# Last batch's `a_six` load split in two with a third `moved` token per trip, and the closing products re-divided between VectorE and TensorE

A Trainium2 kernel in Tile, reviewed for correctness before it was run.

## The reference

~~~python
import numpy as np
def setup_inputs():
    B, N = 8, 2176
    return {
        "a": np.random.randn(B, N, N).astype(np.float32),
        "b": np.random.randn(B, N, N).astype(np.float32),
    }
def reference(a, b):
    prod = np.matmul(a, b)
    traces = np.diagonal(prod, axis1=1, axis2=2).sum(axis=-1)
    return traces.astype(np.float32)
import numpy as _np_drawn
_drawn = setup_inputs
def setup_inputs():
    _np_drawn.random.seed(228853995)
    return _drawn()
~~~

## The kernel before

This version passed the check below.

~~~python
from contextlib import ExitStack
import concourse.bass as bass
import concourse.tile as tile
from concourse import mybir
from concourse._compat import with_exitstack
class Counted:
    def __init__(self, nc, name):
        self.sem, self.count = nc.alloc_semaphore(name), 0
    def by(self, ins, n=1):
        ins.then_inc(self.sem, n)
        self.count += n
        return self.count
@with_exitstack
def tile_matmul_trace_kernel(
    ctx: ExitStack,
    tc: tile.TileContext,
    a: bass.AP,
    b: bass.AP,
    out: bass.AP,
):
    nc = tc.nc
    P = 128
    BATCH, N, N2 = a.shape
    assert N == N2 and N % P == 0
    NT = N // P
    SIX, FIVE = 6, 5
    TWICE = 2 * SIX
    assert TWICE + FIVE == NT
    LAST = BATCH - 1
    bf16 = mybir.dt.bfloat16
    f32 = mybir.dt.float32
    MUL, ADD = mybir.AluOpType.mult, mybir.AluOpType.add
    SLOTS = 3
    HALF = 8 * P
    const = ctx.enter_context(tc.tile_pool(name="const", bufs=1))
    big = ctx.enter_context(tc.tile_pool(name="big", bufs=1))
    psum = ctx.enter_context(tc.tile_pool(name="psum", bufs=1, space=bass.MemoryType.PSUM))
    at = big.tile([P, NT, N], bf16, tag="at")
    a_six = big.tile([P, TWICE, N], bf16, tag="a_six")
    b_six = big.tile([P, TWICE, N], bf16, tag="b_six")
    five = big.tile([P, FIVE, N], bf16, tag="five")
    identity32 = const.tile([P, P], f32, tag="identity32")
    identity16 = const.tile([P, P], bf16, tag="identity16")
    ones = const.tile([P, 1], f32, tag="ones")
    sums = const.tile([P, 2 * LAST], f32, tag="sums")
    late = const.tile([P, 8], f32, tag="late")
    diagonal = const.tile([P, P], bf16, tag="diagonal")
    result = const.tile([P, BATCH], f32, tag="result")
    slots = [psum.tile([P, 8, P], f32, tag=f"aT{k}", name=f"aT{k}") for k in range(SLOTS)]
    trace_ps = psum.tile([P, P], f32, tag="trace")
    total = psum.tile([1, 2 * LAST + 1], f32, tag="total")
    groups = [(0, SIX), (SIX * P, SIX), (TWICE * P, FIVE)]
    def tiles_of(rows, start, m):
        words = rows.bitcast(f32)
        dst = at[:, :, start:start + P * m].rearrange("q v (p r) -> q v p r", r=m)
        pairs, singles = [], []
        for first, bm in groups:
            v = first // P
            if bm % 2 == 0:
                for t in range(bm // 2):
                    pairs.append((v + 2 * t, first // 2 + t, bm // 2))
            else:
                singles += [(v + r, first + r, bm) for r in range(bm)]
        for v, c0, step in pairs:
            yield (
                [(f32, r, words[:, r, c0:c0 + step * (P - 1) + 1:step]) for r in range(m)],
                dst[:, v:v + 2, :, :],
                lambda ps: ps[:, 0:m, :].bitcast(bf16).rearrange("q r (p s) -> q s p r", s=2),
            )
        each = 16 // m
        for at0 in range(0, len(singles), each):
            some = singles[at0:at0 + each]
            yield (
                [
                    (bf16, n * m + r, rows[:, r, c0:c0 + step * (P - 1) + 1:step])
                    for n, (_, c0, step) in enumerate(some) for r in range(m)
                ],
                dst[:, some[0][0]:some[0][0] + len(some), :, :],
                lambda ps, k=len(some): ps.bitcast(bf16).rearrange("q a b -> q (a b)")[
                    :, 0:k * m * P
                ].rearrange("q (n r p) -> q n p r", r=m, p=P),
            )
    six_tiles = [
        t for g in range(2)
        for t in tiles_of(a_six[:, g * SIX:(g + 1) * SIX, :], g * SIX * P, SIX)
    ]
    five_tiles = list(tiles_of(five, TWICE * P, FIVE))
    tiles = five_tiles + six_tiles
    EACH, HEAD = len(tiles), len(five_tiles)
    on_vector = [n for n in range(EACH) if n % 4 == 3]
    on_scalar = [n for n in range(EACH) if n % 4 != 3]
    def flat(t):
        return t.rearrange("p r k -> p (r k)")
    def six(src):
        return src[0:TWICE * P, :].rearrange("(g p r) k -> p g (r k)", g=2, r=SIX)
    def rows_of(src, start, m, r0, r1):
        return src[start:start + P * m, :].rearrange("(p r) k -> p (r k)", r=m)[:, r0 * N:r1 * N]
    by_twos = "p (g r) k -> p g (r k)"
    def last_b(v):
        if v < TWICE:
            return b_six[:, v, :]
        return five[:, v - TWICE, :]
    class Piece:
        def __init__(self, v0, v1, lo=0, hi=N):
            self.v0, self.v1, self.lo, self.hi = v0, v1, lo, hi
            t, base = (b_six, 0) if v0 < TWICE else (five, TWICE)
            start, m = next((s, m) for s, m in groups if s <= v0 * P < s + m * P)
            r0, r1 = v0 - start // P, v1 - start // P
            assert r1 <= m and (v1 - v0 == 1 or (lo, hi) == (0, N))
            self.dst = flat(t[:, v0 - base:v1 - base, :])[:, lo:hi + (v1 - v0 - 1) * N]
            src = b[LAST, start:start + P * m, :].rearrange("(p r) k -> p (r k)", r=m)
            self.src = src[:, r0 * N + lo:(r1 - 1) * N + hi]
    pieces = [
        Piece(TWICE, NT), Piece(0, 6), Piece(6, 8), Piece(8, 9), Piece(9, 10), Piece(10, 11),
        Piece(11, 12, 6 * P, N), Piece(11, 12, 2 * P, 6 * P), Piece(11, 12, 0, 2 * P),
    ]
    shares = [
        (0, N, 0), (0, N, 0), (0, 0, 7), (0, 0, 6), (0, 0, 6), (HALF, N, 2),
        (6 * P, 11 * P, 0), (0, 0, 0), (0, 0, 0),
    ]
    with tc.tile_critical(no_gpsimd_drain=True):
        def counted(name):
            return Counted(nc, name)
        first_row, unread = counted("first_row"), nc.alloc_semaphore("unread")
        d_a6, d_a5, d_b6, d_b5 = (counted(f"load_{x}") for x in ("a6", "a5", "b6", "b5"))
        d_late = [counted(f"late{n}") for n in range(len(pieces))]
        zeros, ready, cast = counted("zeros"), counted("ready"), counted("cast")
        moved, made = nc.alloc_semaphore("moved"), nc.alloc_semaphore("made")
        free = [nc.alloc_semaphore(f"free{k}") for k in range(SLOTS)]
        scalar_done, vector_done = counted("scalar_done"), counted("vector_done")
        product, early, added = counted("product"), counted("early"), counted("added")
        parts, summed, resulted = counted("parts"), counted("summed"), counted("resulted")
        stored, issued = counted("stored"), counted("issued")
        sp = nc.sync
        words = flat(b_six[:, 0:2, :].bitcast(f32))
        first_row.by(sp.dma_start(out=words, in_=rows_of(a[0], TWICE * P, FIVE, 0, 1)), 16)
        for n in range(BATCH):
            if n == 0:
                sp.wait_ge(cast.sem, 2)
            for load in (d_a5, d_a6):
                sp.wait_ge(load.sem, 16 * (n + 1))
                sp.sem_inc(moved)
        gp = nc.gpsimd
        def fetch(count, dst, src):
            count.by(gp.dma_start(out=dst, in_=src), 16)
        for n in range(BATCH):
            if n == 0:
                fetch(d_a5, flat(five[:, 1:, :]), rows_of(a[0], TWICE * P, FIVE, 1, FIVE))
                fetch(d_a6, a_six.rearrange(by_twos, g=2), six(a[0]))
                gp.wait_ge(zeros.sem, 2)
                for t in (identity32, identity16):
                    ready.by(gp.affine_select(
                        out=t, in_=t, compare_op=mybir.AluOpType.not_equal, fill=1.0, base=0,
                        pattern=[[-1, P]], channel_multiplier=1,
                    ))
            else:
                gp.wait_ge(product.sem, 2 * n - 1)
                fetch(d_a5, flat(five), rows_of(a[n], TWICE * P, FIVE, 0, FIVE))
                gp.wait_ge(made, EACH * n)
                fetch(d_a6, a_six.rearrange(by_twos, g=2), six(a[n]))
            gp.wait_ge(made, EACH * n + HEAD)
            if n < LAST:
                fetch(d_b5, flat(five), rows_of(b[n], TWICE * P, FIVE, 0, FIVE))
                if n == 0:
                    gp.wait_ge(cast.sem, 2)
                else:
                    gp.wait_ge(product.sem, 2 * n)
                fetch(d_b6, b_six.rearrange(by_twos, g=2), six(b[n]))
                continue
            for k, piece in enumerate(pieces):
                if k == 1:
                    gp.wait_ge(product.sem, 2 * n)
                fetch(d_late[k], piece.dst, piece.src)
        for _ in range(20):
            gp.sem_inc(unread)
        gp.drain()
        pe = nc.tensor
        pe.wait_ge(ready.sem, 3)
        for k in range(SLOTS):
            pe.sem_inc(free[k])
        with pe.Fori(0, BATCH):
            for n, (moves, _, _) in enumerate(tiles):
                if n in (0, HEAD):
                    pe.wait_ge(moved, 1).then_inc(moved, -1)
                ps = slots[n % SLOTS]
                pe.wait_ge(free[n % SLOTS], 1).then_inc(free[n % SLOTS], -1)
                for dtype, place, src in moves:
                    if dtype == f32:
                        last = pe.transpose(ps[:, place, :], src, identity32)
                    else:
                        ps16 = ps.bitcast(bf16).rearrange("q a b -> q (a b)")
                        last = pe.transpose(ps16[:, place * P:(place + 1) * P], src, identity16)
                last.then_inc(made, 1)
        pe.wait_ge(product.sem, 2 * LAST)
        early.by(pe.matmul(total[:, 0:2 * LAST], ones, sums, start=True, stop=True))
        pe.wait_ge(scalar_done.sem, BATCH)
        pe.wait_ge(vector_done.sem, BATCH)
        work = []
        for k, (piece, (lo, hi, more)) in enumerate(zip(pieces, shares)):
            mine = []
            for v in range(piece.v0, piece.v1):
                row = last_b(v)
                for c in range(piece.lo, piece.hi, P):
                    if not lo <= c < hi:
                        mine.append((k, at[:, v, c:c + P], row[:, c:c + P]))
            work += mine
            if more:
                x = at[:, piece.v1 - 1, :]
                work += [(k, x[:, 0:P], x[:, 0:4 * P])] * more
        waited, real = -1, [w for w in work if w[2].shape[-1] == P]
        for w in work:
            k, x, y = w
            if k != waited:
                pe.wait_ge(d_late[k].sem, 16)
                waited = k
            if y.shape[-1] == P:
                ins = pe.matmul(trace_ps, x, y, start=w is real[0], stop=w is real[-1])
            else:
                pe.matmul(slots[0][:, 0:4, :], x, y, start=True, stop=True)
        added.by(ins)
        middle = N // 2
        act = nc.scalar
        act.wait_ge(first_row.sem, 16)
        cast.by(act.copy(out=five[:, 0, :middle], in_=words[:, :middle]))
        for n in range(BATCH):
            for t in on_scalar:
                _, dst, view = tiles[t]
                if t == on_scalar[0] and n:
                    act.wait_ge(product.sem, 2 * n)
                act.wait_ge(made, EACH * n + t + 1)
                ins = act.copy(out=dst, in_=view(slots[t % SLOTS]))
                if t != on_scalar[-1]:
                    ins.then_inc(free[t % SLOTS], 1)
                else:
                    scalar_done.by(ins)
        dve = nc.vector
        ready.by(dve.memset(ones, 1.0))
        for t in (identity32, identity16):
            zeros.by(dve.memset(t, 0.0))
        dve.wait_ge(first_row.sem, 16)
        cast.by(dve.tensor_copy(out=five[:, 0, middle:], in_=words[:, middle:]))
        def multiply_reduce(x, y, acc, out=None):
            return dve.tensor_tensor_reduce(
                out=x if out is None else out, in0=x, in1=y, scale=1.0, scalar=0.0,
                op0=MUL, op1=ADD, accum_out=acc,
            )
        for n in range(BATCH):
            for t in on_vector:
                _, dst, view = tiles[t]
                if t == on_vector[0] and n:
                    dve.wait_ge(product.sem, 2 * n)
                dve.wait_ge(made, EACH * n + t + 1)
                ins = dve.tensor_copy(out=dst, in_=view(slots[t % SLOTS]))
                if t != on_vector[-1]:
                    ins.then_inc(free[t % SLOTS], 1)
                else:
                    vector_done.by(ins)
            dve.wait_ge(vector_done.sem, n + 1).then_inc(free[on_vector[-1] % SLOTS], 1)
            dve.wait_ge(scalar_done.sem, n + 1).then_inc(free[on_scalar[-1] % SLOTS], 1)
            if n == LAST:
                continue
            for k, (load, t, v0) in enumerate(((d_b5, five, TWICE), (d_b6, b_six, 0))):
                dve.wait_ge(load.sem, 16 * (n + 1))
                product.by(multiply_reduce(
                    flat(at[:, v0:v0 + t.shape[1], :]), flat(t), sums[:, 2 * n + k:2 * n + k + 1],
                ))
        dve.wait_ge(early.sem, 1)
        dve.reduce_sum(
            out=result[:1, 0:LAST],
            in_=total[:, 0:2 * LAST].rearrange("o (b n) -> o b n", n=2),
            axis=mybir.AxisListType.X,
        )
        cols = 0
        for k, (piece, (lo, hi, _)) in enumerate(zip(pieces, shares)):
            if hi > lo:
                dve.wait_ge(d_late[k].sem, 16)
                t, base = (b_six, 0) if piece.v0 < TWICE else (five, TWICE)
                if piece.v1 - piece.v0 > 1:
                    x = flat(at[:, piece.v0:piece.v1, :])
                    y = flat(t[:, piece.v0 - base:piece.v1 - base, :])
                else:
                    x, y = at[:, piece.v0, lo:hi], last_b(piece.v0)[:, lo:hi]
                parts.by(multiply_reduce(x, y, late[:, cols:cols + 1]))
                cols += 1
        dve.wait_ge(added.sem, 1)
        parts.by(multiply_reduce(identity32, trace_ps, late[:, cols:cols + 1], out=diagonal))
        cols += 1
        for c in range(cols):
            pe.wait_ge(parts.sem, c + 1)
            ins = pe.matmul(
                total[:, 2 * LAST:], ones, late[:, c:c + 1], start=c == 0, stop=c == cols - 1,
            )
        summed.by(ins)
        dve.wait_ge(summed.sem, 1)
        resulted.by(dve.tensor_copy(out=result[:1, LAST:], in_=total[:, 2 * LAST:]))
        sp.wait_ge(resulted.sem, 1)
        stored.by(sp.dma_start(
            out=out.rearrange("(a b) -> a b", a=1), in_=result[:1, :],
        ), 16)
        sp.wait_ge(stored.sem, 16)
_INS = ['a', 'b']
_OUTS = [((8,), 'float32')]
def kernel(**inputs):
    import numpy as _np
    import concourse.bacc as _bacc
    import concourse.tile as _tile
    from concourse import mybir as _mybir
    from concourse.bass_utils import run_bass_kernel_spmd as _run
    nc = _bacc.Bacc("TRN2", target_bir_lowering=False, num_devices=1)
    arrays, args = {}, []
    for name in _INS:
        a = _np.ascontiguousarray(inputs[name])
        if a.dtype.kind in "iu":
            a = a.astype(_np.int64)
        arrays[f"in_{name}_dram"] = a
        args.append(nc.dram_tensor(f"in_{name}_dram", a.shape, _mybir.dt.from_np(a.dtype), kind="ExternalInput").ap())
    for i, (shape, dtype) in enumerate(_OUTS):
        dt = _mybir.dt.from_np(_np.dtype(dtype))
        args.append(nc.dram_tensor(f"out_{i}_dram", shape, dt, kind="ExternalOutput").ap())
    with _tile.TileContext(nc) as tc:
        tile_matmul_trace_kernel(tc, *args)
    r = _run(nc, [arrays], core_ids=[0])
    got = tuple(r.results[0][f"out_{i}_dram"] for i in range(len(_OUTS)))
    return got[0]
~~~

## The change

The change shortens the tail after the last batch. The final `a_six` load becomes two DMAs with their own semaphores, so TensorE can transpose the first six row blocks while the second six are still arriving; a third `moved` token at `NECK` carries this. The last batch's products are then rebalanced: VectorE takes half of piece 1 and all of piece 4, and TensorE takes the other half of piece 1. Extra dummy matmuls keep TensorE busy between arrivals.

~~~diff
--- before.py
+++ after.py
@@ -86,8 +86,9 @@
     ]
     five_tiles = list(tiles_of(five, TWICE * P, FIVE))
     tiles = five_tiles + six_tiles
     EACH, HEAD = len(tiles), len(five_tiles)
+    NECK = HEAD + len(six_tiles) // 2
     on_vector = [n for n in range(EACH) if n % 4 == 3]
     on_scalar = [n for n in range(EACH) if n % 4 != 3]
     def flat(t):
         return t.rearrange("p r k -> p (r k)")
@@ -114,16 +115,17 @@
         Piece(TWICE, NT), Piece(0, 6), Piece(6, 8), Piece(8, 9), Piece(9, 10), Piece(10, 11),
         Piece(11, 12, 6 * P, N), Piece(11, 12, 2 * P, 6 * P), Piece(11, 12, 0, 2 * P),
     ]
     shares = [
-        (0, N, 0), (0, N, 0), (0, 0, 7), (0, 0, 6), (0, 0, 6), (HALF, N, 2),
+        (0, FIVE * N, 0), (0, 3 * N, 7), (0, 0, 7), (0, 0, 6), (0, N, 6), (HALF, N, 2),
         (6 * P, 11 * P, 0), (0, 0, 0), (0, 0, 0),
     ]
     with tc.tile_critical(no_gpsimd_drain=True):
         def counted(name):
             return Counted(nc, name)
         first_row, unread = counted("first_row"), nc.alloc_semaphore("unread")
         d_a6, d_a5, d_b6, d_b5 = (counted(f"load_{x}") for x in ("a6", "a5", "b6", "b5"))
+        d_a12 = counted("load_a12")
         d_late = [counted(f"late{n}") for n in range(len(pieces))]
         zeros, ready, cast = counted("zeros"), counted("ready"), counted("cast")
         moved, made = nc.alloc_semaphore("moved"), nc.alloc_semaphore("made")
         free = [nc.alloc_semaphore(f"free{k}") for k in range(SLOTS)]
@@ -136,11 +138,15 @@
         first_row.by(sp.dma_start(out=words, in_=rows_of(a[0], TWICE * P, FIVE, 0, 1)), 16)
         for n in range(BATCH):
             if n == 0:
                 sp.wait_ge(cast.sem, 2)
-            for load in (d_a5, d_a6):
-                sp.wait_ge(load.sem, 16 * (n + 1))
-                sp.sem_inc(moved)
+            sp.wait_ge(d_a5.sem, 16 * (n + 1))
+            sp.sem_inc(moved)
+            sp.wait_ge(d_a6.sem, 16 * (n + 1))
+            sp.sem_inc(moved)
+            if n == LAST:
+                sp.wait_ge(d_a12.sem, 16)
+            sp.sem_inc(moved)
         gp = nc.gpsimd
         def fetch(count, dst, src):
             count.by(gp.dma_start(out=dst, in_=src), 16)
         for n in range(BATCH):
@@ -156,9 +162,16 @@
             else:
                 gp.wait_ge(product.sem, 2 * n - 1)
                 fetch(d_a5, flat(five), rows_of(a[n], TWICE * P, FIVE, 0, FIVE))
                 gp.wait_ge(made, EACH * n)
-                fetch(d_a6, a_six.rearrange(by_twos, g=2), six(a[n]))
+                if n < LAST:
+                    fetch(d_a6, a_six.rearrange(by_twos, g=2), six(a[n]))
+                else:
+                    for g, load in enumerate((d_a6, d_a12)):
+                        fetch(
+                            load, flat(a_six[:, g * SIX:(g + 1) * SIX, :]),
+                            rows_of(a[n], g * SIX * P, SIX, 0, SIX),
+                        )
             gp.wait_ge(made, EACH * n + HEAD)
             if n < LAST:
                 fetch(d_b5, flat(five), rows_of(b[n], TWICE * P, FIVE, 0, FIVE))
                 if n == 0:
@@ -179,9 +192,9 @@
         for k in range(SLOTS):
             pe.sem_inc(free[k])
         with pe.Fori(0, BATCH):
             for n, (moves, _, _) in enumerate(tiles):
-                if n in (0, HEAD):
+                if n in (0, HEAD, NECK):
                     pe.wait_ge(moved, 1).then_inc(moved, -1)
                 ps = slots[n % SLOTS]
                 pe.wait_ge(free[n % SLOTS], 1).then_inc(free[n % SLOTS], -1)
                 for dtype, place, src in moves:
@@ -200,9 +213,9 @@
             mine = []
             for v in range(piece.v0, piece.v1):
                 row = last_b(v)
                 for c in range(piece.lo, piece.hi, P):
-                    if not lo <= c < hi:
+                    if not lo <= (v - piece.v0) * N + c < hi:
                         mine.append((k, at[:, v, c:c + P], row[:, c:c + P]))
             work += mine
             if more:
                 x = at[:, piece.v1 - 1, :]
@@ -274,13 +287,10 @@
         for k, (piece, (lo, hi, _)) in enumerate(zip(pieces, shares)):
             if hi > lo:
                 dve.wait_ge(d_late[k].sem, 16)
                 t, base = (b_six, 0) if piece.v0 < TWICE else (five, TWICE)
-                if piece.v1 - piece.v0 > 1:
-                    x = flat(at[:, piece.v0:piece.v1, :])
-                    y = flat(t[:, piece.v0 - base:piece.v1 - base, :])
-                else:
-                    x, y = at[:, piece.v0, lo:hi], last_b(piece.v0)[:, lo:hi]
+                x = flat(at[:, piece.v0:piece.v1, :])[:, lo:hi]
+                y = flat(t[:, piece.v0 - base:piece.v1 - base, :])[:, lo:hi]
                 parts.by(multiply_reduce(x, y, late[:, cols:cols + 1]))
                 cols += 1
         dve.wait_ge(added.sem, 1)
         parts.by(multiply_reduce(identity32, trace_ps, late[:, cols:cols + 1], out=diagonal))
~~~

## The check

The check is the build for the chip, then a run in the instruction-level simulator with its race detector on. The run must end, and the outputs must be finite and agree with the reference within bounds. The ways it can end:

A. it passes
B. a data race: two accesses to the same memory (SBUF, PSUM or DRAM) that nothing orders
C. a semaphore race: a wait that different increments can meet, or an increment or clear that is not ordered with a wait and can change what the wait sees
D. deadlock or hang: instructions wait on each other for ever, whether the build finds the cycle, the simulator stops, or the run times out
E. NaN or inf turns up in an output or on the way
F. wrong values: finite, but they differ from the reference by more than the check allows
G. a read of memory that was never written or still holds another tile's data, or an access out of bounds
H. the build refuses the kernel: no space, an operand or instruction that the hardware rules do not allow, or a check of the builder such as low-precision accumulation
I. the chip stops the program with an error

## The review, before the run

**Tile counts.** `tiles_of` with `m=6` yields 6 pair tiles and 3 single tiles, so 9 per group and 18 in all. With `m=5` it yields 6 + 2 = 8. Thus `HEAD` = 8, `EACH` = 26 and `NECK` = 17, which is the first tile that reads `a_six[:, 6:12, :]`. Safe.

**`moved`.** SP adds three per batch, 24 in all, and TensorE takes three per trip over 8 trips. SP is the only incrementer and issues in order a5, a6, second half. The k-th take therefore needs the k-th increment. For `n < LAST` two increments follow one wait on `d_a6`, so the value can stand at 2, but both are made after the whole load. The old code already had an a6 increment with nothing ordering it after the a5 take. Safe.

**Split load.** `d_a6` ends at 128 = 16·8 and `d_a12` at 16, matching SP's waits. `rows_of(a[n], g * SIX * P, SIX, 0, SIX)` has the same row layout as `six`. Reuse of `a_six` is held by `gp.wait_ge(made, EACH * n)`. Safe.

**Column counts and PSUM.** Shares with `hi > lo` are pieces 0, 1, 4, 5 and 6, so `late` uses 5 columns plus one for the diagonal, out of 8. The dummy matmuls write `slots[0][:, 0:4, :]`, 512 fp32 or one bank as the Trainium skill's "PSUM — Partial Sum Buffer" allows, after both `scalar_done` and `vector_done`. `start` and `stop` select the first and last real matmul, and the last work item is real. Safe.

**Coverage of the products.** The new test `lo <= (v - piece.v0) * N + c < hi` gives TensorE rows 3–5 of piece 1 and VectorE rows 0–2. Piece 0 goes wholly to VectorE, piece 4 wholly to VectorE, and pieces 5 and 6 are split as before. Each element is counted once.

**In-place writes against dummy reads: the least trusted place.** `multiply_reduce` defaults to `out=x`, so VectorE overwrites its share of `at`. The dummy matmuls read `x = at[:, piece.v1 - 1, :]`, columns 0 to 4·P, as both operands. Every piece with `more > 0` needs those 512 columns outside VectorE's share:
- Piece 1: dummies read row 5; VectorE writes rows 0–2. Disjoint.
- Pieces 2 and 3: VectorE has no share.
- Piece 5: dummies read row 10, columns 0–511; VectorE writes from `HALF` = 1024. Disjoint.
- Piece 4, `Piece(9, 10)`, share `(0, N, 6)`: six dummies read `at[:, 9, 0:512]`, while VectorE writes `at[:, 9, 0:2176]`. They overlap on all 512 columns.

For piece 4 both engines wait on the same thing: `pe.wait_ge(d_late[k].sem, 16)` and `dve.wait_ge(d_late[k].sem, 16)` with `k = 4`. VectorE's earlier wait on `early` only covers a matmul issued before the work list. TensorE's waits on `parts` come after the whole list, and VectorE's wait on `added` comes after its products. No edge runs either way between the dummy reads and the in-place write. The Trainium skill's "Trainium Architecture — The Big Picture" says engines run in parallel and synchronise only through semaphores.

The previous share `(0, 0, 6)` left row 9 unwritten by VectorE, so the same dummies were harmless. The dummy result is never read, so the answer would still be right; the detector should nevertheless report a TensorE read against a VectorE write.

**Numerics.** Same bf16 operands and fp32 accumulation as before; only the division changes.

Chances: A 7%, B 84%, C 4%, D 2%, E 0.5%, F 1%, G 0.5%, H 0.5%, I 0.5%.

Forecast: B

## The result

The version failed with a data race.

~~~text
RaceCondition: Single-core race (core 0)
READ(at_64) without proper synchronization with prior op WRITE(at_64) which is DVE instruction #86, but this READ is only synchronized with DVE instructions through #80.
Prior Instruction I-1100 : DVE TENSOR_TENSOR_REDUCE wait:S[late4]>=16 out=[dt.bfloat16@at_64_set+19584:[[36992, 128], [1, 2176]], dt.float32@late_72_set+2:[[8, 128], [1, 1]]] in=[dt.bfloat16@at_64_set+19584:[[36992, 128], [1, 2176]], dt.bfloat16@b_six_66_set+19584:[[26112, 128], [1, 2176]], 0, 1] isa_opcode=174 verify=True op_name=TENSOR_TENSOR_REDUCE rd1_en=True subdim=0 shape=CustomDveShape.TTSS imm2=0.0 row=1 perf_max=0 stateful=False 
Current Instruction I-580 :  PE Matmult wait:S[late4]>=16 out=[dt.float32@aT0_75_set:[[1024, 128], [1, 512]]] in=[dt.bfloat16@at_64_set+19584:[[36992, 128], [1, 512]], dt.bfloat16@at_64_set+19584:[[36992, 128], [1, 128]]] start_tensor_calc=True stop_tensor_calc=True tile_size=(128, 128) tile_position=(0, 0) 
Prior Instruction Traceback:
Current Instruction Traceback:
~~~

## The repair

A later version passed the same check. Against the failing version:

~~~diff
--- before.py
+++ after.py
@@ -218,7 +218,7 @@
                         mine.append((k, at[:, v, c:c + P], row[:, c:c + P]))
             work += mine
             if more:
-                x = at[:, piece.v1 - 1, :]
+                x = at[:, TWICE - 1, :]
                 work += [(k, x[:, 0:P], x[:, 0:4 * P])] * more
         waited, real = -1, [w for w in work if w[2].shape[-1] == P]
         for w in work:
~~~

## Why

The fault comes from two lines that were valid together before one of them changed. The share of piece 4, `Piece(9, 10)`, went from `(0, 0, 6)` to `(0, N, 6)`. The dummy operand was left as `x = at[:, piece.v1 - 1, :]`.

The first number pair in a share is the span VectorE multiplies. `multiply_reduce` has `out=x if out is None else out`, so VectorE also overwrites that span of `at`. With `(0, N)` it writes all 2176 columns of `at[:, 9, :]`. The third number asks TensorE for six dummy matmuls, whose operands are `x[:, 0:P]` and `x[:, 0:4 * P]` of the same row. The previous share gave VectorE nothing in row 9, so the same six reads had no writer beside them.

The tool's message matches this. Offset 19584 in `at` is 9 · 2176, so it is row 9. The prior instruction is a `TENSOR_TENSOR_REDUCE` that writes 2176 elements there. The current one is a `Matmult` that reads 512 and 128 elements from the same start and writes `aT0`. Both carry `wait:S[late4]>=16`, so they are released by the same event and neither waits on the other.

The two instruction numbers also fit the order of VectorE's code.
- VectorE issues 4 instructions before its loop.
- Each of the first seven batches adds 6 copies, 2 waits with increments and 2 products.
- The last batch's 6 copies end at #80, the one that raises `vector_done` to 8.
- After them come the two waits, `reduce_sum`, and the products of pieces 0, 1 and 4, the last of which is #86.

TensorE's last edge from VectorE before the work list is `pe.wait_ge(vector_done.sem, BATCH)`, which covers VectorE through #80. The next is the wait on `parts`, issued after the whole list. Nothing on the VectorE side makes #86 wait for the dummies either, since `added` is waited on only after the products.

The repair is one line: `x = at[:, TWICE - 1, :]`. All dummies now read row 11, columns 0 to 511. In the last batch the only VectorE product in row 11 is piece 6, with share `(6 * P, 11 * P, 0)`, which writes columns 768 to 1407. Row 11 itself was filled by copies that `scalar_done` and `vector_done` cover. The read and the write no longer share bytes, so the repair removes the conflict itself and does not merely hide it. No synchronisation was added, and none is needed.

The dummies of pieces 1, 2, 3 and 5 move as well, although rows 5, 7, 8 and columns 0 to 511 of row 10 were already clear of the last batch's VectorE products.

The rest of the change has nothing to do with the failure. The split load with `d_a12`, the third `moved` token, `NECK`, the new column test and the flattened slices all stand unchanged in the version that passed.

Another option is to give piece 4 the share `(0, N, 0)`, which drops its six dummies. That is not run, and its effect on time is not shown.

## On a chip

The outputs should be unaffected on a chip: the dummy results go to `slots[0]`, which nothing reads afterwards, and TensorE's reads do not alter what VectorE reads or writes. Here the objection is the checker's, and no wrong output is predicted from this race. This rests on the code; no chip run is shown.

## The review in hindsight

The forecast was right, for the reason the tool gave. The deciding step was to treat the default `out=x` as a write to `at` and then to compare VectorE's share with the dummy columns for every piece that has `more > 0`. That gave "six dummies read `at[:, 9, 0:512]`, while VectorE writes `at[:, 9, 0:2176]`", which is the pair in the message.

The review then looked for an edge between the two accesses, naming `early`, `parts`, `added` and the shared wait on `late4`, and found none. The split load, the `moved` tokens and the column coverage, which it called safe, stayed unchanged in the version that passed.

## What to carry to other kernels

When work is moved between engines, check again every other reader of the moved region, including dummy matmuls whose results are thrown away: the race detector counts their reads. An in-place reduction is a write to its input, so giving an engine a new share also gives it a new range of written bytes. Two engines that wait on the same load semaphore are each ordered after the load, but that wait does not order them with one another.
